# A change to a kernel

A Trainium2 kernel in raw Bass. Each change is traced through the code before it is run; then its result is given, and at the end why.

## The inputs

From the reference program:

~~~python
D_MODEL = 1024
BATCH = 1
SEQ = 512
DEPTH = 1
SSD_INNER = 2 * D_MODEL
SSD_HEAD_DIM = 64
SSD_HEADS = SSD_INNER // SSD_HEAD_DIM
SSD_GROUPS = 8
SSD_HEADS_PER_GROUP = SSD_HEADS // SSD_GROUPS
SSD_STATE = 128
SSD_CONV = 4
SSD_CHUNK = 128
SSD_CONV_DIM = SSD_INNER + 2 * SSD_GROUPS * SSD_STATE
SC_WIDTH = D_MODEL
SC_KERNEL = 3
N_EXPERTS = 64
TOP_K = 8
N_EXPERT_GROUPS = 8
TOPK_EXPERT_GROUPS = 4
D_EXPERT = 256
ROUTED_SCALE = 2.5
MOE_BLOCK = 128
LN_EPS = 1e-5
RMS_EPS = 1e-5
ALPHA = (2.0 * DEPTH) ** 0.25
BETA = (8.0 * DEPTH) ** -0.25
_IN_SIZES = (SSD_INNER, SSD_CONV_DIM, SSD_HEADS, SC_WIDTH, SC_WIDTH, SC_WIDTH, D_MODEL, D_MODEL)
IN_COLS = int(sum(_IN_SIZES))
IN_SPLITS = [int(v) for v in np.cumsum(_IN_SIZES)[:-1]]
DEPTH_2 = 2
N_MIXERS = 2
N_A = (DEPTH_2 + 1) // 2
N_B = DEPTH_2 // 2
A_HEADS = 16
A_QK_DIM = 64
A_V_DIM = 64
A_KV_RANK = 256
IDX_HEADS = 8
IDX_DIM = 64
TOPK_MAX = 256
A_IN = A_SPLITS[-1] + IDX_HEADS
B_HEADS = 8
B_HEAD_DIM = 64
def setup_inputs(seed=0):
    out = dict(first_inputs(seed))
    for name, value in second_inputs(seed + 1).items():
        if name != "x":
            out[name + "_2"] = value
    return out
def setup_inputs(seed=0):
    import zlib
    import numpy as np
    out = dict(_drawn_inputs(seed))
    spreads = {}
    factors = {'ssd_conv_b': 8.0,
     'ssd_D': 8.0,
     'ssd_norm_w': 3.74,
     'ada_b_2': 3.578,
     'a_kv_norm_2': 8.0,
     'b_subln_2': 8.0}
    for name, (base, spread) in spreads.items():
        noise = np.random.default_rng([zlib.crc32(name.encode()), seed]).standard_normal(out[name].shape)
        drawn = base * np.exp(spread * noise) if base else spread * noise
        out[name] = __import__('jax').numpy.asarray(drawn.astype(out[name].dtype))
    for name, factor in factors.items():
        out[name] = (out[name] * factor).astype(out[name].dtype)
    return out
~~~

## The kernel

This version passes the check below. Parts that the changes do not touch are left out, as marked.

~~~python
import math
from contextlib import ExitStack
import numpy as np
import concourse.bass as bass
from concourse import mybir
F32 = mybir.dt.float32
I32 = mybir.dt.int32
ALU = mybir.AluOpType
ACT = mybir.ActivationFunctionType
AX_X = mybir.AxisListType.X
P = 128
D = 1024
T = 512
KD = D // P
TT = T // P
NEG = -1e30
GONE = -3e38
FOUND = 1e30
NEWTON = 4
SSD_INNER = 2 * D
SSD_GROUPS = 8
SSD_HEADS = 32
HPG = SSD_HEADS // SSD_GROUPS
SSD_STATE = 128
HEAD = 64
GW = HPG * HEAD
# ... lines 27 to 36 left out
N_EXPERTS = 64
D_EXPERT = 256
FE = D_EXPERT // P
ROUTED_SCALE = 2.5
PER_TOKEN = 8
BLOCK = P
NBLK = 96
ADA_T = 2
EPS = 1e-5
ALPHA_1 = 2.0 ** 0.25
ALPHA_2 = 4.0 ** 0.25
KV_RANK = 256
# ... lines 49 to 53 left out
IDX_HEADS = 8
IDX_DIM = 64
TOPK = 128
REL_BUCKETS = 32
REL_MAX_DIST = 128
HEADS = 16
D_FF = 4 * D
NVEC = T + P
LAM_INIT = 0.8 - 0.6 * math.exp(-0.3 * 1)
def bucket_onehot():
    dist = T - 1 - np.arange(NVEC)
    n = np.maximum(dist, 0)
    exact = REL_BUCKETS // 2
    nf = np.maximum(n, 1).astype(np.float32)
    large = exact + (np.log(nf / np.float32(exact)) / np.float32(math.log(REL_MAX_DIST / exact))
                     * np.float32(REL_BUCKETS - exact)).astype(np.int32)
    bucket = np.where(n < exact, n, np.minimum(large, REL_BUCKETS - 1))
    bucket = np.where(dist < 0, REL_BUCKETS, bucket)
    return (np.arange(REL_BUCKETS + 1)[:, None] == bucket[None, :]).astype(np.float32)
def counting_rows():
    tokens = np.arange(P)[:, None] + P * np.arange(TT)[None, :]
    blocks = np.broadcast_to(np.arange(NBLK)[None, :], (P, NBLK))
    return np.concatenate([tokens, blocks], axis=1).astype(np.float32)
INDEX_P = dict(ckv_p=1, iw_p=2, ckv_T=3)
START_P = dict(pcol_T=1, bias_p=2)
DECAY_P = dict(dt_p=1, acs_p=2)
DECAY_V = dict(dt_abs=1, da_ready=2, dec_arg=3, dts_ready=4)
ROUTE_P = dict(router_p=1, counts_p=2, g2_p=3, ends_p=4, blk_p=5, rows_p=6)
ROUTE_V = dict(chosen=1, ends=2, slots=3, past_e=4, blk_e=5, row_i=6)
YG_IN = ("xg_in0", "xg_in1", "yg_in2", "yg_in3")
YG_PAST = (16 * NBLK // 2, 16 * NBLK // 2, 0, 0)
DSA_PAST = dict(pfree=24, proj=24, qkv=24, s_free=64, s=64, l=64, p=64, pn=64, tr=64 + 2, pT=64, pv=8,
                o_free=8, strip_free=8, strip_in=64)
NO_PAST = {name: 0 for name in DSA_PAST}
class Link:
    def __init__(self, eng, sem):
        self.eng, self.sem, self.base, self.k = eng, sem, 0, 0
    def mark(self, ins):
        self.k += 1
        ins.then_inc(self.sem, 1)
    def wait(self):
        self.eng.wait_ge(self.sem, self.base + self.k)
    def __call__(self, ins):
        self.mark(ins)
        self.wait()
    def enter(self, turn, each):
        self.start, self.each = self.base + self.k, each
        self.base, self.k = turn * each + self.start, 0
    def leave(self, turns):
        assert self.k == self.each, (self.k, self.each)
        self.base, self.k = self.start + turns * self.each, 0
class Slots:
    def __init__(self, stages, slots):
        self.at = {}
        fills, dmas = [0] * slots, [0] * slots
        for name, turns, units in stages:
            each_f, each_d = [0] * slots, [0] * slots
            entry = []
            for s, n in units:
                each_d[s] += n
                entry.append((s, fills[s] + each_f[s], dmas[s] + each_d[s]))
                each_f[s] += 1
            self.at[name] = [(s, f, each_f[s], d, each_d[s]) for s, f, d in entry]
            for s in range(slots):
                fills[s] += turns * each_f[s]
                dmas[s] += turns * each_d[s]
    def slot(self, name, u):
        return self.at[name][u][0]
    def free(self, name, u, turn):
        _, f, each, _, _ = self.at[name][u]
        return turn * each + (f + 1)
    def full(self, name, u, turn):
        _, _, _, d, each = self.at[name][u]
        return turn * (16 * each) + 16 * d
STAGES = [
    ("ada", 3, [(0, 1), (1, 1), (2, 1), (3, 1)]),
    ("short", 4, [(0, 3), (1, 3)]),
    ("ssd", 4, [(2, 3), (3, 1), (0, 3), (1, 1)]),
# ... lines 132 to 145 left out
INPUTS = [
# ... lines 147 to 153 left out
STOP = 99
DUMP = {}
def program(nc, a, onehot, counting, out):
    ctx = ExitStack()
    with ctx:
        def sb(name, shape):
            return ctx.enter_context(nc.sbuf_tensor(name, shape, F32))
        sems = {}
        def sem(name):
            if name not in sems:
                sems[name] = ctx.enter_context(nc.semaphore(name))
            return sems[name]
        w_in = a["w_in"][0].rearrange("(k p) n -> p k n", p=P)
        w_ada = a["w_ada"][0].rearrange("(k p) n -> p k n", p=P)
        w_ada_2 = a["ada_w_2"]
# ... lines 169 to 172 left out
        w_gate = a["w_gate"][0].rearrange("e (k p) n -> e p k n", p=P)
        w_up = a["w_up"][0].rearrange("e (k p) n -> e p k n", p=P)
        w_down = a["w_down"][0].rearrange("e (k p) n -> e p k n", p=P)
# ... lines 176 to 188 left out
        xhat_dram = nc.dram_tensor("xhat_dram", (T, D), F32, kind="Internal").ap()
        row_tok = nc.dram_tensor("row_tok", (NBLK * BLOCK, 1), F32, kind="Internal").ap()
        y_rows = nc.dram_tensor("y_rows", (NBLK * BLOCK, D), F32, kind="Internal").ap()
        g2_dram = nc.dram_tensor("g2_dram", (KD, P), F32, kind="Internal").ap()
        bias_dram = nc.dram_tensor("bias_dram", (HEADS, NVEC), F32, kind="Internal").ap()
        strips_dram = nc.dram_tensor("strips_dram", (HEADS, P, T), F32, kind="Internal").ap()
        xr = sb("xr", [P, TT, D])
        hT = sb("hT", [P, KD, T])
        W = sb("W", [P, 4, 4096])
        R = sb("R", [P, 20736])
# ... lines 199 to 201 left out
        ones = sb("ones", [P, P])
        prow = sb("prow", [P, 4, P])
        pcol = sb("pcol", [P, 4, P])
        mod = sb("mod", [P, 3 * 48])
        csil = sb("csil", [P, 16])
# ... lines 207 to 211 left out
        ps = ctx.enter_context(nc.psum_tensor("ps", [P, 8, 512], F32))
        def region(at, *shape):
            n = int(np.prod(shape))
            v = R[:, at:at + n]
            if len(shape) == 2:
                return v.rearrange("p (a b) -> p a b", a=shape[0])
            if len(shape) == 3:
                return v.rearrange("p (a b c) -> p a b c", a=shape[0], b=shape[1])
            return v
        def rows(v):
            return v.rearrange("(j p) -> j p", p=P)
# ... lines 223 to 234 left out
        PROWS = [64, 96, 128, 75]
# ... lines 236 to 241 left out
        ring = Slots(STAGES, 4)
        landed = [sem(f"landed{i}") for i in range(4)]
        used = [sem(f"used{i}") for i in range(4)]
        def unit(name, u, at, *shape):
            n = int(np.prod(shape))
            v = W[:, ring.slot(name, u), at:at + n]
            if len(shape) == 2:
                return v.rearrange("p (a b) -> p a b", a=shape[0])
            if len(shape) == 3:
                return v.rearrange("p (a b c) -> p a b c", a=shape[0], b=shape[1])
            return v
        def view(base, at, *shape):
            n = int(np.prod(shape))
            v = base[:, at:at + n]
            if len(shape) == 2:
                return v.rearrange("p (a b) -> p a b", a=shape[0])
            if len(shape) == 3:
                return v.rearrange("p (a b c) -> p a b c", a=shape[0], b=shape[1])
            return v
# ... lines 261 to 265 left out
        outT = view(R, 16384, KD, T)
# ... lines 267 to 278 left out
        scan = [view(R, 3072 + 96 * i, 96) for i in range(2)]
        nblk = view(R, 3264, N_EXPERTS)
        first = view(R, 3328, N_EXPERTS)
        past_e = view(R, 3392, NBLK)
        blk_e = view(R, 3488, NBLK)
        pendc = view(R, 3584, 1)
        g2r = view(R, 3600, P)
        key8 = view(R, 3728, TT, PER_TOKEN)
        mine = view(R, 6656, TT * PER_TOKEN, N_EXPERTS)
        xg = [view(R, 6656 + D * i, D) for i in range(2)]
        xT = view(R, 8704, KD, BLOCK)
        ybuf = [view(R, 9728 + D * i, D) for i in range(2)]
        row_i = view(R, 11776, NBLK)
# ... lines 292 to 297 left out
        adaw = view(R, 12288, KD, ADA_T * P)
# ... lines 299 to 301 left out
        adas = view(R, 16128, ADA_T * P)
# ... lines 303 to 346 left out
        dts = sb("dts", [P, 7, TT, SSD_HEADS])
        DT, DA, ACS, ODEC, DEC, CDEC, DSK = range(7)
        gs = [sb(f"gs{i}", [P, 7, TT, HPG]) for i in range(2)]
        dtw = sb("dtw", [P, 4, TT, SSD_HEADS])
        rowp = sb("rowp", [P, 3 * SSD_HEADS + N_EXPERTS])
        dtb, alog, dskip, rbias = (rowp[:, 0:32], rowp[:, 32:64], rowp[:, 64:96], rowp[:, 96:160])
        def spread(v, shape):
            return v.to_broadcast(shape)
        def on(n):
            return STOP >= n
        def slots(eng, proj, core, steps, links=None):
            def slot(pg, cg, par, turn):
                for k in range(steps):
                    if cg is not None:
                        core(k, cg, 1 - par)
                    if pg is not None:
                        proj(k, pg, par, turn)
# ... lines 364 to 376 left out
                def _(dve):
                    for n, v in enumerate((R, mod, dts, xr, hT)):
                        nc.vector.memset(v[tuple(slice(None) for _ in v.shape)], 0.0).then_inc(sem("dbg0"), 1)
                    dve.wait_ge(sem("dbg0"), 5)
        block = ctx.enter_context(nc.Block())
        @block.sync
        def _(sp):
            for i, (dst, src) in enumerate(small):
                sp.dma_start(dst, src).then_inc(sem("prow_in"), 16)
            sp.dma_start(xr[:, :, :], x_in).then_inc(sem("x_in"), 16)
            def fill(name, u, turn, *parts):
                s = ring.slot(name, u)
                sp.wait_ge(used[s], ring.free(name, u, turn))
                for dst, src in parts:
                    sp.dma_start(dst, src).then_inc(landed[s], 16)
            with sp.Fori(0, 3) as i:
                for u in range(4):
# ... lines 394 to 423 left out
            for u in range(2):
                fill("w_o", u, 0, (unit("w_o", u, 0, KD, 512), w_o[:, :, 512 * u:512 * u + 512]))
            sp.wait_ge(sem("ssd_y_T"), 2 * SSD_GROUPS)
            sp.dma_start(xr[:, :, :], x_in).then_inc(sem("x_in"), 16)
            if not on(6):
                return
            fill("shared", 0, 0, (unit("shared", 0, 0, KD, D_EXPERT), sh_gate[:, :, :]),
                 (unit("shared", 0, 2048, KD, D_EXPERT), sh_up[:, :, :]))
            fill("shared", 1, 0, (unit("shared", 1, 0, FE, D), sh_down[:, :, :]))
            sp.wait_ge(sem("xhat_out"), 16)
            sp.wait_ge(sem("route_v"), ROUTE_V["blk_e"])
            with sp.Fori(0, NBLK // 2) as i:
                for u in range(2):
                    e = sp.value_load(blk_e[0:1, bass.ds(i * 2 + u, 1)].bitcast(I32), min_val=0,
                                      max_val=N_EXPERTS - 1)
                    fill("moe", 2 * u, i,
                         (unit("moe", 2 * u, 0, KD, D_EXPERT), w_gate[e]),
                         (unit("moe", 2 * u, 2048, KD, D_EXPERT), w_up[e]))
                    fill("moe", 2 * u + 1, i, (unit("moe", 2 * u + 1, 0, FE, D), w_down[e]))
                    if u == 0:
                        sp.wait_ge(sem("ada_sum"), i + 13)
                        src = bass.AP(w_ada_2.tensor, ((i * 43) >> 10) * (D * 6 * D - 6 * D) + i * (ADA_T * P),
                                      [[6 * D, P], [P * 6 * D, KD], [1, ADA_T * P]])
                        sp.dma_start(adaw, src).then_inc(sem("adaw_in"), 16)
            if not on(8):
                return
            fill("index", 0, 0,
                 (unit("index", 0, 0, KD, KV_RANK), a_w_in[:, :, CKV0:CKV0 + KV_RANK]),
                 (unit("index", 0, 2048, KD, IDX_HEADS), a_w_in[:, :, IW0:IW0 + IDX_HEADS]),
                 (unit("index", 0, 2112, KD, P)[:, :, 0:IDX_DIM], a_w_in[:, :, IK0:IK0 + IDX_DIM]),
# ... lines 454 to 465 left out
            def mlp(layer):
                with sp.Fori(0, 2) as i:
                    for u in range(4):
                        fill(f"up{layer}", u, i, (unit(f"up{layer}", u, 0, KD, 512),
                                                  mlp_w1[layer][:, :, bass.ds(i * 2048 + u * 512, 512)]))
                with sp.Fori(0, 2) as i:
                    for u in range(4):
                        fill(f"down{layer}", u, i, (unit(f"down{layer}", u, 0, D_FF // P, P),
                                                    mlp_w2[layer][:, :, bass.ds(i * 512 + u * P, P)]))
# ... lines 475 to 489 left out
            for t in range(TT):
                sp.wait_ge(sem("res_x"), 5 * TT + t + 1)
                sp.dma_start(out_v[:, t, :], xr[:, t, :]).then_inc(sem("out_done"), 16)
            sp.wait_ge(sem("out_done"), 16 * TT)
# ... lines 494 to 523 left out
            def gains(n, g, b, sem_name, count):
                pool.wait_ge(sem(sem_name), count)
                pool.dma_start(lngb[:, 0, :], g.partition_broadcast(P)).then_inc(sem("ln_in"), 16)
                pool.dma_start(lngb[:, 1, :], b.partition_broadcast(P)).then_inc(sem("ln_in"), 16)
# ... lines 528 to 561 left out
                    pool.wait_ge(sem("moe_x_p"), i * 2 + (u + 1))
# ... lines 563 to 571 left out
            pool.wait_ge(sem("moe_x_p"), 2 + NBLK)
# ... lines 573 to 581 left out
            def strips(past):
                with pool.Fori(0, 4) as i:
                    for u in range(2):
                        c = i * 2 + u
                        pool.wait_ge(sem("att_strip_free"), c + 1 + past["strip_free"])
                        src = strips_dram[bass.ds(c * 2, 2)].rearrange("h q s -> q h s")
                        pool.dma_start(strip[u], src).then_inc(sem(f"strip_in{u}"), 16)
# ... lines 589 to 599 left out
        def _(pe):
# ... lines 601 to 603 left out
            def have(name, u, turn=0):
                pe.wait_ge(landed[ring.slot(name, u)], ring.full(name, u, turn))
            def spent(ins, name, u):
                ins.then_inc(used[ring.slot(name, u)], 1)
# ... lines 608 to 619 left out
                    pe.wait_ge(sem("ada_sum"), i * 4 + (u + 1))
# ... lines 621 to 624 left out
            def to_T(n, src, src_ready, base=0):
                for t in range(TT):
                    pe.wait_ge(sem(src_ready), base + t + 1)
                    for k in range(KD):
                        last = nc.tensor.transpose(ps[:, k, t * P:(t + 1) * P],
                                                   src[:, t, k * P:(k + 1) * P], ident[:, :])
                last.then_inc(sem("hT_turned"), 1)
# ... lines 632 to 763 left out
            def project(n, name, rhs, ready, count):
                pe.wait_ge(sem(ready), count)
                for u in range(2):
                    have(name, u)
                    w = unit(name, u, 0, KD, 512)
                    for j in range(4):
                        for k in range(KD):
                            last = mm(ps[:, 4 * u + j, :], w[:, k, j * P:(j + 1) * P], rhs[:, k, :],
                                      start=(k == 0), stop=(k == KD - 1))
                        if j < 3:
                            last.then_inc(sem("branch_p"), 1)
                    spent(last, name, u)
            def from_T(n, src):
                pe.wait_ge(sem("branch_ready"), (n + 1) * KD)
                for t in range(TT):
                    for k in range(KD):
                        last = nc.tensor.transpose(ps[:, 2 * t + k // 4, (k % 4) * P:(k % 4 + 1) * P],
                                                   src[:, k, t * P:(t + 1) * P], ident[:, :])
                    last.then_inc(sem("res_b"), 1)
# ... lines 783 to 812 left out
            last.then_inc(sem("route_p"), 1)
            nc.tensor.transpose(ps[0:KD, 3, 0:P], mod[:, 40:48], ident[:, :]).then_inc(sem("route_p"), 1)
            have("shared", 1)
            pe.wait_ge(sem("sh_h"), FE)
            w = unit("shared", 1, 0, FE, D)
            for d in range(KD):
# ... lines 819 to 826 left out
            pe.wait_ge(sem("route_v"), ROUTE_V["ends"])
            nc.tensor.transpose(ps[0:N_EXPERTS, 2, 0:P], scan[0][:, 32:96], ident[:, :]).then_inc(sem("route_p"), 1)
            pe.wait_ge(sem("route_v"), ROUTE_V["past_e"])
            mm(ps[:, 2, 0:NBLK], ones[0:N_EXPERTS, :], past_e[0:N_EXPERTS, :], start=True, stop=True).then_inc(sem("route_p"), 1)
            pe.wait_ge(sem("rows_out"), 16 * TT * PER_TOKEN + 16)
            pe.wait_ge(sem("route_v"), ROUTE_V["blk_e"])
            nc.tensor.transpose(ps[:, 2, 0:NBLK], rowt[0:NBLK, :], ident[0:NBLK, 0:NBLK]).then_inc(sem("route_p"), 1)
            def turn_rows(u, turn):
                pe.wait_ge(sem(f"xg_in{u}"), turn * 16 + 16)
                for k in range(KD):
                    last = nc.tensor.transpose(ps[:, k // 4, (k % 4) * P:(k % 4 + 1) * P], xg[u][:, k * P:(k + 1) * P],
                                               ident[:, :])
                last.then_inc(sem("moe_x_p"), 1)
            def block_ada(i):
                pe.wait_ge(sem("ada_sum"), i + 14)
                for j in range(ADA_T):
                    mm(ps[:, 3, 256 + j:257 + j], adas[:, j * P:(j + 1) * P], ones[:, 0:1], start=True, stop=True)
            def block_gu(u, turn, ada=None):
                b = turn * 2 + u
                if not (isinstance(b, int) and b == 0):
                    pe.wait_ge(sem("moe_h"), b)
                if ada is not None:
                    block_ada(ada)
                have("moe", 2 * u, turn)
                pe.wait_ge(sem("moe_x"), turn * (2 * KD) + KD * (u + 1))
                w = unit("moe", 2 * u, 0, 2, KD, D_EXPERT)
                for n in range(2):
                    for f in range(FE):
                        for k in range(KD):
                            last = mm(ps[:, 2 + n, f * BLOCK:(f + 1) * BLOCK], w[:, n, k, f * P:(f + 1) * P],
                                      xT[:, k, :], start=(k == 0), stop=(k == KD - 1))
                    if n == 0:
                        last.then_inc(sem("moe_g"), 1)
                spent(last, "moe", 2 * u)
            def block_down(u, turn):
                have("moe", 2 * u + 1, turn)
                pe.wait_ge(sem("moe_h"), turn * 2 + (u + 1))
                for n in range(2):
                    pe.wait_ge(sem(f"moe_y{n}"), turn * 2 + (u + 1))
                w = unit("moe", 2 * u + 1, 0, FE, D)
                for n in range(2):
                    for f in range(FE):
                        last = mm(ps[:, 4 + 2 * u + n, :], he[u][:, f, :], w[:, f, 512 * n:512 * n + 512],
                                  start=(f == 0), stop=(f == FE - 1))
                spent(last, "moe", 2 * u + 1)
            pe.wait_ge(sem("sh_free"), KD)
            turn_rows(0, 0)
            block_gu(0, 0)
            with pe.Fori(0, NBLK // 2 - 1) as i:
                turn_rows(1, i)
                block_down(0, i)
                block_gu(1, i, ada=i)
                turn_rows(0, i + 1)
                block_down(1, i)
                block_gu(0, i + 1)
            turn_rows(1, NBLK // 2 - 1)
            block_down(0, NBLK // 2 - 1)
            block_gu(1, NBLK // 2 - 1, ada=NBLK // 2 - 1)
            block_down(1, NBLK // 2 - 1)
            for n in range(2):
                pe.wait_ge(sem(f"moe_y{n}"), 2 + NBLK)
            pe.wait_ge(sem("moe_h"), NBLK)
            from_T(1, outT)
            if not on(8):
                return
# ... lines 892 to 1077 left out
        def _(act):
            A = nc.scalar.activation
# ... lines 1080 to 1092 left out
            def to_T(n, scale, bias):
                act.wait_ge(sem("hT_turned"), n + 1)
                for k in range(KD):
                    A(hT[:, k, :], ps[:, k, :], ACT.Identity, scale=scale[:, k:k + 1],
                      bias=bias[:, k:k + 1]).then_inc(sem("hT_ready"), 1)
# ... lines 1098 to 1171 left out
            def evac(n, name, dst, scale):
                for k in range(KD):
                    u, j = k // 4, k % 4
                    if j < 3:
                        act.wait_ge(sem("branch_p"), 6 * n + 3 * u + j + 1)
                    else:
                        act.wait_ge(used[ring.slot(name, u)], ring.free(name, u, 0) + 1)
                    A(dst[:, k, :], ps[:, k, :], ACT.Copy, scale=scale[:, k:k + 1]).then_inc(sem("branch_ready"), 1)
            if not on(5):
# ... lines 1181 to 1193 left out
            for d in range(KD):
                if d < KD - 1:
                    act.wait_ge(sem("sh_d"), d + 1)
                else:
                    act.wait_ge(used[1], ring.free("shared", 1, 0) + 1)
                A(outT[:, d, :], ps[:, 4 + d % 4, :], ACT.Copy, scale=mod[:, 40 + d:41 + d]).then_inc(sem("sh_free"), 1)
            def block_x(u, turn):
                act.wait_ge(sem("moe_x_p"), turn * 2 + (u + 3))
                for k in range(KD):
                    A(xT[:, k, :], ps[:, k // 4, (k % 4) * P:(k % 4 + 1) * P], ACT.Identity,
                      scale=mod[:, 32 + k:33 + k], bias=mod[:, 24 + k:25 + k]).then_inc(sem("moe_x"), 1)
            def block_tanh(u, turn):
                act.wait_ge(sem("moe_g"), turn * 2 + (u + 1))
                A(tge, ps[:, 2, 0:FE * BLOCK], ACT.Tanh, scale=0.5).then_inc(sem("moe_t"), 1)
            def block_y(u, turn):
                act.wait_ge(sem(f"y_out{u}"), turn * 16 + 16)
                act.wait_ge(used[ring.slot("moe", 2 * u + 1)], ring.free("moe", 2 * u + 1, turn) + 1)
                A(ybuf[u][:, 0:512], ps[:, 4 + 2 * u, :], ACT.Copy).then_inc(sem("moe_y0"), 1)
                for n in range(2):
                    act.wait_ge(sem(f"moe_y{n}"), turn * 2 + (u + 3))
                act.dma_start(y_rows[bass.ds(turn * (2 * BLOCK) + u * BLOCK, BLOCK), :], ybuf[u]).then_inc(
                    sem(f"y_out{u}"), 16)
            block_x(0, 0)
            block_tanh(0, 0)
            with act.Fori(0, NBLK // 2 - 1) as i:
                block_x(1, i)
                block_y(0, i)
                block_tanh(1, i)
                block_x(0, i + 1)
                block_y(1, i)
                block_tanh(0, i + 1)
            block_x(1, NBLK // 2 - 1)
            block_y(0, NBLK // 2 - 1)
            block_tanh(1, NBLK // 2 - 1)
            block_y(1, NBLK // 2 - 1)
            act.wait_ge(sem("sh_free"), KD)
            act.sem_inc(sem("branch_ready"), KD)
            if not on(8):
                return
            to_T(2, mod[:, 56:64], mod[:, 48:56])
            act.wait_ge(sem("index_p"), INDEX_P["ckv_p"])
# ... lines 1235 to 1237 left out
            act.sem_inc(sem("ckv_sq"), 1)
            act.wait_ge(used[ring.slot("index", 0)], ring.free("index", 0, 0) + 1)
            A(ikT, ps[:, 3, :], ACT.Copy).then_inc(sem("iqk"), 1)
            for j in range(4):
                if j < 3:
                    act.wait_ge(sem("iq_p"), j + 1)
                else:
                    act.wait_ge(used[ring.slot("index", 1)], ring.free("index", 1, 0) + 1)
                A(iqT[:, j, :], ps[:, 4 + j, :], ACT.Copy).then_inc(sem("iqk"), 1)
            act.wait_ge(sem("ckv_rstd"), 1)
# ... lines 1248 to 1266 left out
                def proj(k, g, par, turn):
                    n = {2: 0, 8: 1, 11: 2}.get(k)
                    if k == 5 and dsa:
                        act.wait_ge(sem("uk_p"), g + 1)
                        A(ukT[:, :, :].rearrange("p r c -> p (r c)"), ps[:, 6, 0:KV_RANK],
                          ACT.Copy).then_inc(sem("uk_T"), 1)
                    if n is not None:
                        act.wait_ge(sem("att_proj"), g * 3 + (n + 1) + past["proj"])
                        A(qkv[par][:, n, :], ps[:, 5 + n, :], ACT.Copy).then_inc(sem("att_qkv"), 1)
                    if k == 11:
                        act.wait_ge(sem("att_qkv"), g * 3 + 3 + past["qkv"])
                        act.sem_inc(sem("att_pfree"), 3)
# ... lines 1279 to 1316 left out
            def mlp(layer):
# ... lines 1318 to 1329 left out
                with act.Fori(0, 2) as i:
                    for u in range(4):
                        act.wait_ge(used[u], ring.free(name, u, i) + 1)
                        A(outT[:, bass.ds(i * 4 + u, 1), :], ps[:, u, :], ACT.Copy,
                          scale=mod[:, bass.ds(i * 4 + (m0 + 40 + u), 1)]).then_inc(sem("branch_ready"), 1)
            mlp(0)
            if not on(10):
# ... lines 1337 to 1344 left out
        def _(dve):
            V = nc.vector
            link = Link(dve, sem("dve_link"))
# ... lines 1348 to 1356 left out
            def root(r, v, tmp):
                link(V.tensor_scalar(r.bitcast(I32), v.bitcast(I32), -0.5, float(0x5F3759DF), ALU.mult, ALU.add))
                for _ in range(NEWTON):
                    link(V.tensor_tensor(tmp, r, r, ALU.mult))
                    link(V.scalar_tensor_tensor(tmp, tmp, -0.5, v, ALU.mult, ALU.mult))
                    link(V.scalar_tensor_tensor(r, tmp, 1.5, r, ALU.add, ALU.mult))
            def layer_norm(t, src, dst):
                for h in range(2):
                    link.mark(V.bn_stats(stats[:, t, 6 * h:6 * h + 6], src[:, t, 512 * h:512 * h + 512]))
                link.wait()
                link(V.bn_aggr(mv[:, t, :], stats[:, t, :]))
                link(V.tensor_scalar(rtmp[:, 0, t:t + 1], mv[:, t, 1:2], EPS, None, ALU.add))
                root(rstd[:, t:t + 1], rtmp[:, 0, t:t + 1], rtmp[:, 1, t:t + 1])
                return V.tensor_scalar(dst[:, t, :], src[:, t, :], mv[:, t, 0:1], rstd[:, t:t + 1],
                                       ALU.subtract, ALU.mult)
            dve.wait_ge(sem("x_in"), 16)
            for t in range(TT):
                layer_norm(t, xr, xhat).then_inc(sem("ln0_x"), 1)
            dve.wait_ge(sem("pcol_ready"), 1)
            dve.wait_ge(sem("c_tanh"), 1)
            link(V.scalar_tensor_tensor(csil[:, :], csil[:, :], 1.0, pcol[:, 0, 0:16], ALU.add, ALU.mult))
            V.tensor_scalar(csil[:, :], csil[:, :], 0.5, None, ALU.mult).then_inc(sem("csil"), 1)
            link.mark(V.tensor_scalar(pcol[:, 2, :], pcol[:, 2, :], 0.5, None, ALU.mult))
            link(V.tensor_scalar(conv_b, conv_b, 0.5, None, ALU.mult))
            dve.wait_ge(sem("lam_in"), 16)
            for n in range(2):
                link(V.tensor_tensor(lamb[:, 2 * n, :], lamb[:, 2 * n, :], lamb[:, 2 * n + 1, :], ALU.mult))
                link(V.reduce_sum(lamv[:, n:n + 1], lamb[:, 2 * n, :], AX_X))
# ... lines 1385 to 1389 left out
            def weigh(dst, w, c):
                for k in range(KD):
                    if k == 0:
                        ins = V.tensor_scalar(dst, w[:, k, :], c[:, k:k + 1], None, ALU.mult)
                    else:
                        ins = V.scalar_tensor_tensor(dst, w[:, k, :], c[:, k:k + 1], dst, ALU.mult, ALU.add)
                    link(ins)
                dve.sem_inc(sem("ada_sum"), 1)
            with dve.Fori(0, 3) as i:
                link.enter(i, 4 * KD + 1)
                for u in range(4):
                    dve.wait_ge(landed[ring.slot("ada", u)], ring.full("ada", u, i))
                    weigh(ada0[u], unit("ada", u, 0, KD, 512), csil[:, 0:KD])
                    dve.sem_inc(used[ring.slot("ada", u)], 1)
# ... lines 1404 to 1412 left out
            dve.sem_inc(sem("ada_sum"), 1)
# ... lines 1414 to 1463 left out
            def ssd_silu(k, g, par):
                dst = xsT[:, k, :] if k < 2 else bcT[par][:, k - 2, :]
                dve.wait_ge(sem("ssd_tanh"), g * 4 + (k + 1))
                V.scalar_tensor_tensor(dst, th[:, k % 2, :], 1.0, acc[:, k % 2, :], ALU.add,
                                       ALU.mult).then_inc(sem("ssd_silu"), 1)
# ... lines 1469 to 1490 left out
            def per_head(n, par, t=None):
                if t is None:
                    v = gs[par][:, n, :, :].rearrange("p t h -> p (t h)")
                    return v.unsqueeze(2).to_broadcast([P, TT * HPG, HEAD])
                return gs[par][:, n, t, :].unsqueeze(2).to_broadcast([P, HPG, HEAD])
# ... lines 1496 to 1573 left out
            def residual(n, alpha, more=None):
                dve.wait_ge(sem("ln_in"), 32 * (n + 1))
                for t in range(TT):
                    dve.wait_ge(sem("res_b"), TT * n + t + 1)
                    link(V.scalar_tensor_tensor(xr[:, t, :], xr[:, t, :], alpha,
                                                ps[:, 2 * t:2 * t + 2, :].rearrange("p b c -> p (b c)"),
                                                ALU.mult, ALU.add))
                    if more is not None:
                        link(V.tensor_tensor(xr[:, t, :], xr[:, t, :], more[:, t, :], ALU.add))
                    link(layer_norm(t, xr, xr))
                    link(V.tensor_tensor(xr[:, t, :], xr[:, t, :], lngb[:, 0, :], ALU.mult))
                    V.tensor_tensor(xr[:, t, :], xr[:, t, :], lngb[:, 1, :], ALU.add).then_inc(sem("res_x"), 1)
# ... lines 1586 to 1631 left out
            for f in range(FE):
# ... lines 1633 to 1635 left out
                else:
                    dve.wait_ge(used[0], ring.free("shared", 0, 0) + 1)
                link(V.scalar_tensor_tensor(tg[:, f, :], tg[:, f, :], 1.0, ps[:, 4 + 2 * f, :], ALU.add, ALU.mult))
                link(V.scalar_tensor_tensor(hexp[:, f, :], tg[:, f, :], 0.5, ps[:, 5 + 2 * f, :], ALU.mult, ALU.mult))
# ... lines 1640 to 1645 left out
            for m in range(1, TT):
                link(V.scalar_tensor_tensor(nblk, total, float(BLOCK * m), nblk, ALU.is_gt, ALU.add))
            link(V.tensor_copy(scan[0][:, 32:96], nblk))
            for m in range(6):
                src, dst, s = scan[m % 2], scan[1 - m % 2], 1 << m
                link(V.tensor_tensor(dst[:, 32:96], src[:, 32:96], src[:, 32 - s:96 - s], ALU.add))
            dve.sem_inc(sem("route_v"), 1)
            link(V.tensor_tensor(first, scan[0][:, 32:96], nblk, ALU.subtract))
            link(V.tensor_scalar(first, first, float(BLOCK), None, ALU.mult))
            link(V.tensor_tensor(e3(1), ps[:, 1, 0:TT * N_EXPERTS].rearrange("p (t e) -> p t e", t=TT),
                                 first.unsqueeze(1).to_broadcast([P, TT, N_EXPERTS]), ALU.add))
            link(V.tensor_tensor(e2(1), e2(1), e2(2), ALU.mult))
            for t in range(TT):
# ... lines 1659 to 1672 left out
                    link.mark(V.scalar_tensor_tensor(mine[:, PER_TOKEN * t + j, :], rt[:, 1, t, :], key8[:, t, j:j + 1],
                                                     rt[:, 5, t, :], ALU.is_equal, ALU.mult))
            link.wait()
            link(V.reduce_sum(gate8.rearrange("p t j -> p (t j)"), mine, AX_X))
            dve.wait_ge(sem("route_p"), ROUTE_P["rows_p"])
            V.tensor_copy(row_i.bitcast(I32), ps[:, 2, 0:NBLK]).then_inc(sem("route_v"), 1)
            def block_h(u, turn, ada=None):
                dve.wait_ge(sem("moe_t"), turn * 2 + (u + 1))
                link(V.scalar_tensor_tensor(tge, tge, 1.0, ps[:, 2, 0:FE * BLOCK], ALU.add, ALU.mult))
                dve.wait_ge(used[ring.slot("moe", 2 * u)], ring.free("moe", 2 * u, turn) + 1)
                if ada is not None:
                    link(V.tensor_tensor(mod[:, bass.ds(ada * ADA_T + 48, ADA_T)], ps[:, 3, 256:256 + ADA_T],
                                         pcol[:, 1, bass.ds(ada * ADA_T, ADA_T)], ALU.add))
                V.tensor_tensor(he[u].rearrange("p f b -> p (f b)"), tge, ps[:, 3, 0:FE * BLOCK],
                                ALU.mult).then_inc(sem("moe_h"), 1)
            def block_y(u, turn):
                dve.wait_ge(sem(f"y_out{u}"), turn * 16 + 16)
                dve.wait_ge(used[ring.slot("moe", 2 * u + 1)], ring.free("moe", 2 * u + 1, turn) + 1)
                V.tensor_copy(ybuf[u][:, 512:1024], ps[:, 5 + 2 * u, :]).then_inc(sem("moe_y1"), 1)
            block_h(0, 0)
            with dve.Fori(0, NBLK // 2 - 1) as i:
                link.enter(i, 3 + KD)
                dve.wait_ge(sem("adaw_in"), i * 16 + 16)
                weigh(adas, adaw, csil[:, 8:16])
                block_y(0, i)
                block_h(1, i, ada=i)
                block_y(1, i)
                block_h(0, i + 1)
                link.leave(NBLK // 2 - 1)
            dve.wait_ge(sem("adaw_in"), 16 * (NBLK // 2))
            weigh(adas, adaw, csil[:, 8:16])
            block_y(0, NBLK // 2 - 1)
            block_h(1, NBLK // 2 - 1, ada=NBLK // 2 - 1)
            block_y(1, NBLK // 2 - 1)
            for c in (56, 80, 104, 128):
                link.mark(V.tensor_scalar(mod[:, c:c + 16], mod[:, c:c + 16], 1.0, None, ALU.add))
            link.wait()
            dve.sem_inc(sem("moe_out"), 1)
            dve.wait_ge(sem("g2_moved"), 32)
            for n in range(TT * PER_TOKEN):
# ... lines 1713 to 1760 left out
                def proj(k, g, par, turn):
                    pass
# ... lines 1763 to 1807 left out
            def mlp(layer):
                with dve.Fori(0, 2) as i:
                    for n in range(16):
                        dve.wait_ge(sem("up_free"), i * 16 + (32 * layer + n + 1 + 8))
                        v = h1T[:, bass.ds(i * 16 + n, 1), :]
                        V.tensor_tensor(v, v, v, ALU.mult).then_inc(sem("up_squared"), 1)
                residual(3 + 2 * layer, ALPHA_2)
# ... lines 1815 to 1822 left out
        DUMP.update( xr=xr, hT=hT, R=R, mod=mod, pcol=pcol, dts=dts)
def kernel(**inputs):
# ... lines 1825 to 1828 left out
    for name in INPUTS:
        v = np.ascontiguousarray(inputs[name])
        arrays["in_" + name] = v
        aps[name] = nc.dram_tensor("in_" + name, v.shape, F32, kind="ExternalInput").ap()
    arrays["bucket_onehot"] = bucket_onehot()
    onehot = nc.dram_tensor("bucket_onehot", arrays["bucket_onehot"].shape, F32, kind="ExternalInput").ap()
    arrays["counting"] = counting_rows()
    counting = nc.dram_tensor("counting", (P, TT + NBLK), F32, kind="ExternalInput").ap()
    out = nc.dram_tensor("out", (1, T, D), F32, kind="ExternalOutput").ap()
# ... lines 1838 to 1841 left out
~~~

## The check

Each version is built for the chip and then run in the instruction-level simulator with its race detector on. The run must end, and the outputs must be finite and agree with the reference within bounds. A version can fail by a data race, a semaphore race, a deadlock, NaN or inf, wrong values, a read of memory that it has not written, or a refusal by the build. The simulator fills memory that was never written with NaN and refuses most reads of bytes that still belong to an earlier tile.

## Change 1, to the kernel above

~~~diff
--- before.py
+++ after.py
@@ -105,6 +105,7 @@
 class Slots:
     def __init__(self, stages, slots):
         self.at = {}
+        self.dmas = {name: [n for _, n in units] for name, _, units in stages}
         fills, dmas = [0] * slots, [0] * slots
         for name, turns, units in stages:
             each_f, each_d = [0] * slots, [0] * slots
@@ -122,6 +123,9 @@
     def free(self, name, u, turn):
         _, f, each, _, _ = self.at[name][u]
         return turn * each + (f + 1)
+    def before(self, name, u):
+        _, _, _, d, each = self.at[name][u]
+        return 16 * d - 16 * self.dmas[name][u]
     def full(self, name, u, turn):
         _, _, _, d, each = self.at[name][u]
         return turn * (16 * each) + 16 * d
@@ -282,6 +286,8 @@
         past_e = view(R, 3392, NBLK)
         blk_e = view(R, 3488, NBLK)
         pendc = view(R, 3584, 1)
+        spare = view(R, 3585, 1)
+        spare_i = view(R, 3586, 1)
         g2r = view(R, 3600, P)
         key8 = view(R, 3728, TT, PER_TOKEN)
         mine = view(R, 6656, TT * PER_TOKEN, N_EXPERTS)
@@ -350,6 +356,9 @@
         dtw = sb("dtw", [P, 4, TT, SSD_HEADS])
         rowp = sb("rowp", [P, 3 * SSD_HEADS + N_EXPERTS])
         dtb, alog, dskip, rbias = (rowp[:, 0:32], rowp[:, 32:64], rowp[:, 64:96], rowp[:, 96:160])
+        LAST = NBLK // 2 - 1
+        def with_rows(eng, i):
+            return i * 2 + 3 >= eng.value_load(spare_i[0:1, 0:1].bitcast(I32), min_val=0, max_val=NBLK)
         def spread(v, shape):
             return v.to_broadcast(shape)
         def on(n):
@@ -432,19 +441,40 @@
             fill("shared", 1, 0, (unit("shared", 1, 0, FE, D), sh_down[:, :, :]))
             sp.wait_ge(sem("xhat_out"), 16)
             sp.wait_ge(sem("route_v"), ROUTE_V["blk_e"])
-            with sp.Fori(0, NBLK // 2) as i:
-                for u in range(2):
-                    e = sp.value_load(blk_e[0:1, bass.ds(i * 2 + u, 1)].bitcast(I32), min_val=0,
-                                      max_val=N_EXPERTS - 1)
-                    fill("moe", 2 * u, i,
-                         (unit("moe", 2 * u, 0, KD, D_EXPERT), w_gate[e]),
-                         (unit("moe", 2 * u, 2048, KD, D_EXPERT), w_up[e]))
-                    fill("moe", 2 * u + 1, i, (unit("moe", 2 * u + 1, 0, FE, D), w_down[e]))
-                    if u == 0:
-                        sp.wait_ge(sem("ada_sum"), i + 13)
-                        src = bass.AP(w_ada_2.tensor, ((i * 43) >> 10) * (D * 6 * D - 6 * D) + i * (ADA_T * P),
-                                      [[6 * D, P], [P * 6 * D, KD], [1, ADA_T * P]])
-                        sp.dma_start(adaw, src).then_inc(sem("adaw_in"), 16)
+            def fill_gu(u, turn):
+                e = sp.value_load(blk_e[0:1, bass.ds(turn * 2 + u, 1)].bitcast(I32), min_val=0,
+                                  max_val=N_EXPERTS - 1)
+                fill("moe", 2 * u, turn,
+                     (unit("moe", 2 * u, 0, KD, D_EXPERT), w_gate[e]),
+                     (unit("moe", 2 * u, 2048, KD, D_EXPERT), w_up[e]))
+            def fill_down(u, turn):
+                e = sp.value_load(blk_e[0:1, bass.ds(turn * 2 + u, 1)].bitcast(I32), min_val=0,
+                                  max_val=N_EXPERTS - 1)
+                fill("moe", 2 * u + 1, turn, (unit("moe", 2 * u + 1, 0, FE, D), w_down[e]))
+            def fill_ada(i):
+                sp.wait_ge(sem("ada_sum"), i + 13)
+                src = bass.AP(w_ada_2.tensor, ((i * 43) >> 10) * (D * 6 * D - 6 * D) + i * (ADA_T * P),
+                              [[6 * D, P], [P * 6 * D, KD], [1, ADA_T * P]])
+                sp.dma_start(adaw, src).then_inc(sem("adaw_in"), 16)
+            fill_gu(0, 0)
+            sp.wait_ge(landed[ring.slot("moe", 0)], ring.full("moe", 0, 0))
+            for n in range(1, 4):
+                sp.wait_ge(landed[ring.slot("moe", n)], ring.before("moe", n))
+            with sp.Fori(0, LAST) as i:
+                fill_ada(i)
+                with sp.If(with_rows(sp, i)):
+                    fill_down(0, i)
+                    fill_gu(1, i)
+                    fill_down(1, i)
+                    fill_gu(0, i + 1)
+                with sp.Else():
+                    for n, turn in ((1, i), (2, i), (3, i), (0, i + 1)):
+                        sp.wait_ge(used[ring.slot("moe", n)], ring.free("moe", n, turn))
+                        sp.sem_inc(landed[ring.slot("moe", n)], 16 * ring.dmas["moe"][n])
+            fill_ada(LAST)
+            fill_down(0, LAST)
+            fill_gu(1, LAST)
+            fill_down(1, LAST)
             if not on(8):
                 return
             fill("index", 0, 0,
@@ -840,7 +870,9 @@
             def block_ada(i):
                 pe.wait_ge(sem("ada_sum"), i + 14)
                 for j in range(ADA_T):
-                    mm(ps[:, 3, 256 + j:257 + j], adas[:, j * P:(j + 1) * P], ones[:, 0:1], start=True, stop=True)
+                    last = mm(ps[:, 3, 256 + j:257 + j], adas[:, j * P:(j + 1) * P], ones[:, 0:1],
+                              start=True, stop=True)
+                return last
             def block_gu(u, turn, ada=None):
                 b = turn * 2 + u
                 if not (isinstance(b, int) and b == 0):
@@ -872,17 +904,28 @@
             pe.wait_ge(sem("sh_free"), KD)
             turn_rows(0, 0)
             block_gu(0, 0)
-            with pe.Fori(0, NBLK // 2 - 1) as i:
-                turn_rows(1, i)
-                block_down(0, i)
-                block_gu(1, i, ada=i)
-                turn_rows(0, i + 1)
-                block_down(1, i)
-                block_gu(0, i + 1)
-            turn_rows(1, NBLK // 2 - 1)
-            block_down(0, NBLK // 2 - 1)
-            block_gu(1, NBLK // 2 - 1, ada=NBLK // 2 - 1)
-            block_down(1, NBLK // 2 - 1)
+            with pe.Fori(0, LAST) as i:
+                with pe.If(with_rows(pe, i)):
+                    turn_rows(1, i)
+                    block_down(0, i)
+                    block_gu(1, i, ada=i)
+                    turn_rows(0, i + 1)
+                    block_down(1, i)
+                    block_gu(0, i + 1)
+                with pe.Else():
+                    pe.wait_ge(sem("moe_x"), i * (2 * KD) + KD)
+                    pe.wait_ge(sem("xg_in1"), i * 16 + 16)
+                    pe.wait_ge(sem("xg_in0"), i * 16 + 32)
+                    pe.sem_inc(sem("moe_x_p"), 2)
+                    pe.wait_ge(sem("moe_h"), i * 2 + 1)
+                    spent(block_ada(i), "moe", 2)
+                    pe.sem_inc(sem("moe_g"), 2)
+                    for n in (0, 1, 3):
+                        pe.sem_inc(used[ring.slot("moe", n)], 1)
+            turn_rows(1, LAST)
+            block_down(0, LAST)
+            block_gu(1, LAST, ada=LAST)
+            block_down(1, LAST)
             for n in range(2):
                 pe.wait_ge(sem(f"moe_y{n}"), 2 + NBLK)
             pe.wait_ge(sem("moe_h"), NBLK)
@@ -1215,17 +1258,28 @@
                     sem(f"y_out{u}"), 16)
             block_x(0, 0)
             block_tanh(0, 0)
-            with act.Fori(0, NBLK // 2 - 1) as i:
-                block_x(1, i)
-                block_y(0, i)
-                block_tanh(1, i)
-                block_x(0, i + 1)
-                block_y(1, i)
-                block_tanh(0, i + 1)
-            block_x(1, NBLK // 2 - 1)
-            block_y(0, NBLK // 2 - 1)
-            block_tanh(1, NBLK // 2 - 1)
-            block_y(1, NBLK // 2 - 1)
+            with act.Fori(0, LAST) as i:
+                with act.If(with_rows(act, i)):
+                    block_x(1, i)
+                    block_y(0, i)
+                    block_tanh(1, i)
+                    block_x(0, i + 1)
+                    block_y(1, i)
+                    block_tanh(0, i + 1)
+                with act.Else():
+                    act.wait_ge(sem("moe_x_p"), i * 2 + 5)
+                    act.sem_inc(sem("moe_x"), 2 * KD)
+                    act.wait_ge(sem("moe_g"), i * 2 + 3)
+                    act.sem_inc(sem("moe_t"), 2)
+                    act.sem_inc(sem("moe_y0"), 2)
+                    for u in range(2):
+                        act.wait_ge(sem(f"y_out{u}"), i * 16 + 16)
+                        act.dma_start(y_rows[bass.ds(i * (2 * BLOCK) + u * BLOCK, BLOCK), :],
+                                      outT[:, 0:2, :].rearrange("p k c -> p (k c)")).then_inc(sem(f"y_out{u}"), 16)
+            block_x(1, LAST)
+            block_y(0, LAST)
+            block_tanh(1, LAST)
+            block_y(1, LAST)
             act.wait_ge(sem("sh_free"), KD)
             act.sem_inc(sem("branch_ready"), KD)
             if not on(8):
@@ -1375,7 +1429,7 @@
             dve.wait_ge(sem("pcol_ready"), 1)
             dve.wait_ge(sem("c_tanh"), 1)
             link(V.scalar_tensor_tensor(csil[:, :], csil[:, :], 1.0, pcol[:, 0, 0:16], ALU.add, ALU.mult))
-            V.tensor_scalar(csil[:, :], csil[:, :], 0.5, None, ALU.mult).then_inc(sem("csil"), 1)
+            link(V.tensor_scalar(csil[:, :], csil[:, :], 0.5, None, ALU.mult))
             link.mark(V.tensor_scalar(pcol[:, 2, :], pcol[:, 2, :], 0.5, None, ALU.mult))
             link(V.tensor_scalar(conv_b, conv_b, 0.5, None, ALU.mult))
             dve.wait_ge(sem("lam_in"), 16)
@@ -1649,6 +1703,9 @@
             for m in range(6):
                 src, dst, s = scan[m % 2], scan[1 - m % 2], 1 << m
                 link(V.tensor_tensor(dst[:, 32:96], src[:, 32:96], src[:, 32 - s:96 - s], ALU.add))
+            link(V.tensor_scalar(spare, scan[0][:, 95:96], -1.0, float(NBLK), ALU.mult, ALU.add))
+            link.mark(V.tensor_copy(spare_i.bitcast(I32), spare))
+            link(V.tensor_scalar(scan[0][:, 32:96], scan[0][:, 32:96], spare, None, ALU.add))
             dve.sem_inc(sem("route_v"), 1)
             link(V.tensor_tensor(first, scan[0][:, 32:96], nblk, ALU.subtract))
             link(V.tensor_scalar(first, first, float(BLOCK), None, ALU.mult))
@@ -1676,13 +1733,15 @@
             link(V.reduce_sum(gate8.rearrange("p t j -> p (t j)"), mine, AX_X))
             dve.wait_ge(sem("route_p"), ROUTE_P["rows_p"])
             V.tensor_copy(row_i.bitcast(I32), ps[:, 2, 0:NBLK]).then_inc(sem("route_v"), 1)
+            def add_ada(i):
+                link(V.tensor_tensor(mod[:, bass.ds(i * ADA_T + 48, ADA_T)], ps[:, 3, 256:256 + ADA_T],
+                                     pcol[:, 1, bass.ds(i * ADA_T, ADA_T)], ALU.add))
             def block_h(u, turn, ada=None):
                 dve.wait_ge(sem("moe_t"), turn * 2 + (u + 1))
                 link(V.scalar_tensor_tensor(tge, tge, 1.0, ps[:, 2, 0:FE * BLOCK], ALU.add, ALU.mult))
                 dve.wait_ge(used[ring.slot("moe", 2 * u)], ring.free("moe", 2 * u, turn) + 1)
                 if ada is not None:
-                    link(V.tensor_tensor(mod[:, bass.ds(ada * ADA_T + 48, ADA_T)], ps[:, 3, 256:256 + ADA_T],
-                                         pcol[:, 1, bass.ds(ada * ADA_T, ADA_T)], ALU.add))
+                    add_ada(ada)
                 V.tensor_tensor(he[u].rearrange("p f b -> p (f b)"), tge, ps[:, 3, 0:FE * BLOCK],
                                 ALU.mult).then_inc(sem("moe_h"), 1)
             def block_y(u, turn):
@@ -1690,20 +1749,30 @@
                 dve.wait_ge(used[ring.slot("moe", 2 * u + 1)], ring.free("moe", 2 * u + 1, turn) + 1)
                 V.tensor_copy(ybuf[u][:, 512:1024], ps[:, 5 + 2 * u, :]).then_inc(sem("moe_y1"), 1)
             block_h(0, 0)
-            with dve.Fori(0, NBLK // 2 - 1) as i:
+            with dve.Fori(0, LAST) as i:
                 link.enter(i, 3 + KD)
                 dve.wait_ge(sem("adaw_in"), i * 16 + 16)
                 weigh(adas, adaw, csil[:, 8:16])
-                block_y(0, i)
-                block_h(1, i, ada=i)
-                block_y(1, i)
-                block_h(0, i + 1)
-                link.leave(NBLK // 2 - 1)
-            dve.wait_ge(sem("adaw_in"), 16 * (NBLK // 2))
+                with dve.If(with_rows(dve, i)):
+                    block_y(0, i)
+                    block_h(1, i, ada=i)
+                    block_y(1, i)
+                    block_h(0, i + 1)
+                link.k = KD
+                with dve.Else():
+                    dve.wait_ge(sem("moe_t"), i * 2 + 3)
+                    dve.wait_ge(used[ring.slot("moe", 2)], ring.free("moe", 2, i) + 1)
+                    add_ada(i)
+                    dve.sem_inc(sem("dve_link"), 2)
+                    link.k += 2
+                    dve.sem_inc(sem("moe_h"), 2)
+                    dve.sem_inc(sem("moe_y1"), 2)
+                link.leave(LAST)
+            dve.wait_ge(sem("adaw_in"), 16 * (LAST + 1))
             weigh(adas, adaw, csil[:, 8:16])
-            block_y(0, NBLK // 2 - 1)
-            block_h(1, NBLK // 2 - 1, ada=NBLK // 2 - 1)
-            block_y(1, NBLK // 2 - 1)
+            block_y(0, LAST)
+            block_h(1, LAST, ada=LAST)
+            block_y(1, LAST)
             for c in (56, 80, 104, 128):
                 link.mark(V.tensor_scalar(mod[:, c:c + 16], mod[:, c:c + 16], 1.0, None, ALU.add))
             link.wait()
~~~

### Trace

1. Hunks in order.
- `Slots`: adds `dmas` and `before`, Python arithmetic only.
- Views: `spare` and `spare_i` at R columns 3585 and 3586.
- `LAST = 47` and `with_rows`: condition `i*2 + 3 >= spare`, read on each engine.
- SP: one first fill, waits on `landed`, then If/Else per trip.
- PE: `block_ada` returns its last matmul; If/Else touching `moe_x_p`, `moe_g`, `used`, bank 3.
- ACT: If/Else touching `moe_x`, `moe_t`, `moe_y0`, `y_out0/1`, and DMAs from `outT` to `y_rows`.
- DVE: `csil` written under `link`, its own semaphore increment gone; spare computed and `scan[0]` shifted; `add_ada`; If/Else touching `dve_link`, `moe_h`, `moe_y1`.

2. `before` and the views. For a slot used once in a stage, `16 * d - 16 * self.dmas[name][u]` is the total landed before the stage. `pendc` ends at 3585 and `g2r` starts at 3600, so 3585 and 3586 lie in a gap of the printed views. R does not grow.

3. Routing shift. Six scan steps end in `scan[0]` (m=5 has src scan[1]), so column 95 is the total block count. `spare` = 96 - total, waited by `link`. The marked `tensor_copy` to `spare_i` is covered by the next `link`, whose wait counts both. Only then does `dve.sem_inc(sem("route_v"), 1)` run. A [P,1] fp32 pointer scalar is legal on VectorE, as the Trainium skill's Vector page states. `first` is taken from the shifted ends, so real blocks occupy spare..95 and slots move with them. PE's transpose for block experts reads the shifted ends after ROUTE_V["ends"]. A leading empty block lies below every end, so it should count zero past experts; the lines forming `past_e` are partly left out.

4. Does each engine read `spare_i` after its write? SP waits `route_v` at 5. PE waits `ends` and `blk_e`. DVE waited on `link`. ACT reads it after `block_x(0, 0)`, whose `moe_x_p` wait needs PE's `turn_rows(0, 0)`, issued after PE's `route_v` wait. All ordered.

5. Which blocks are skipped? A trip is skipped when 2i+3 < spare, so blocks 2i to 2i+2 are empty. The condition is monotone: skips first, runs after. Take spare 40: i=18 has 39 < 40, skipped; i=19 has 41, run. Trip 19 does `block_down(0, 19)` on block 38, whose `he[0]` is stale from block 0. Block 38 < 40 is empty, so no token gathers it. Block 40 is produced by `block_gu(0, 20)` in trip 19. Trip 46 has 95; 4096 assignments make at least 32 blocks, so spare is at most 64 and trip 46 runs. `gu(0, LAST)` is therefore real.

6. PE and ACT counts. The base of `moe_x_p` is 2, as "2 + NBLK" and `u + 3` show. Entering skip i it is 2i+3; +2 gives 2i+5, what ACT waits. Pool's gather of block 2i+2 needs 2i+3, so `xg_in0 >= 16i+32` can be met without this increment. The later gather into xg[1] needs 2i+4, after PE has seen xg_in1 complete. No buffer is overwritten while a gather is in flight, and there is no cycle.

7. Could a sequencer increment overtake an engine one? The skill says TensorE's sequencer waits only for dispatch. In trip 0 PE first waits `moe_x >= 8`, which needs ACT's wait for the transposes' increment. It then waits `moe_h >= 1`, which needs `moe_g` 1, `moe_t` 1 and `used` of unit 0. So `sem_inc(moe_g, 2)` and the `used` increments follow their predecessors. ACT's `moe_x` increment follows PE having seen the eight earlier ones; its `moe_t` increment follows a `moe_g` that depended on `moe_h`. Slot 1's shared use is behind `sh_free >= KD`. That suspicion closes for these counters.

8. Bank 3. `block_ada(i)` writes columns 256..257 after `moe_h >= 2i+1`. For i=0 that is after `block_h(0, 0)` read bank 3; for i=1 DVE has added 2, after `add_ada(0)` was waited through `link`. DVE reads only after `used` of unit 2 reaches `free + 1`, attached to the last matmul by `spent`. No two engines meet in the bank. DVE rewrites `adas` after the same wait, so the operand is safe too.

9. DVE link. After `weigh` k = 8. The If side adds 2 in `block_h(1)` and 1 in `block_h(0)`: 11. `link.k = KD` emits nothing. The Else side adds one waited `add_ada` and `sem_inc(dve_link, 2)`: 11. `leave` checks 3+KD = 11. Both branches advance the hardware semaphore by 11. `moe_h` after skip i is 2i+3, what PE's next trip asks.

10. SP. `fill_gu(0, 0)` is waited to `full`, and the other slots to `before`, so no DMA increment is in flight when a skip's `sem_inc` comes. Skips add 16*dmas (32 or 16), as `full` advances per turn. In skip i the wait for unit 0 at turn i+1 needs turn i consumed: `block_gu(0, 0)` for i=0, PE's Else of trip i-1 later. First run trip 19: `landed` for unit 1 becomes `full` only after the real DMA. PE waits `have` there, so it does not read an unfilled slot.

11. Deadlock by the new fill order? Trip i of SP: ada, down0, gu1, down1, gu0(i+1). PE's order in a trip is down0, gu1, down1, gu0(i+1), the same. `fill_ada(i)` waits `ada_sum >= i+13`, met by weigh i-1, which needs only `adaw_in` and DVE's previous trip. That trip's `block_h(0, i)` needs gu0(i), already filled in SP's trip i-1. No cycle.

12. ACT's DMAs. `outT[:, 0:2, :]` merges to 128 x 1024, matching the `y_rows` slice. ACT wrote `outT` earlier; is that complete? The `moe_x_p` wait depends on PE's `sh_free >= KD`, so yes. `y_out{u}` is waited at 16i+16 before each increment of 16, so one DMA is in flight per semaphore. The last ones are waited by `block_y(u, LAST)`. The data is finite and lands in empty blocks.

13. `moe_y0` and `moe_y1` gain 2 per skip on the engines that count them in the run branch. In the first run trip j, ACT waits 2j+u+3 after its own increment: base 2 + 2j + u + 1. PE waits 2j+u+1. Consistent.

14. `csil`. No printed line waits on `sem("csil")`; lines 1385 to 1389 and other stretches are left out, so an unseen waiter cannot be excluded. On the printed code the `link` wait orders the write before `weigh`, and the later Fori bases come from `base + k`, which absorb the extra count.

15. Weighing. No printed count or order fails. The riskiest new access is bank 3 written by `block_ada` in the Else with no weight matmuls around it; it closes with `pe.wait_ge(sem("moe_h"), i * 2 + 1)` on one side and DVE's `used` wait on the other. What remains open is an unseen `csil` waiter and the builder's handling of a register comparison in `If`. The forecast is a pass.

Verdict before the run: it passes the check (chance of passing: 77 in 100).

### Result

The version passed the check.

## Why change 1 passed

A near version failed with a semaphore race:

~~~text
SemaphoreRace: Activation (I-5723) increments semaphore 237:moe_t from 1 to 3 and is not ordered after DVE (I-9575)'s wait for it >= 1, which can be met by Activation (I-5634) (incremented it to 1) and also by this update: on hardware the wait may pass after either.
~~~

From that version to this one:

~~~diff
--- before.py
+++ after.py
@@ -469,5 +469,6 @@
                     fill_gu(0, i + 1)
                 with sp.Else():
-                    for n in range(4):
+                    for n, turn in ((1, i), (2, i), (3, i), (0, i + 1)):
+                        sp.wait_ge(used[ring.slot("moe", n)], ring.free("moe", n, turn))
                         sp.sem_inc(landed[ring.slot("moe", n)], 16 * ring.dmas["moe"][n])
             fill_ada(LAST)
@@ -913,4 +914,5 @@
                     block_gu(0, i + 1)
                 with pe.Else():
+                    pe.wait_ge(sem("moe_x"), i * (2 * KD) + KD)
                     pe.wait_ge(sem("xg_in1"), i * 16 + 16)
                     pe.wait_ge(sem("xg_in0"), i * 16 + 32)
@@ -1266,9 +1268,13 @@
                     block_tanh(0, i + 1)
                 with act.Else():
+                    act.wait_ge(sem("moe_x_p"), i * 2 + 5)
                     act.sem_inc(sem("moe_x"), 2 * KD)
+                    act.wait_ge(sem("moe_g"), i * 2 + 3)
                     act.sem_inc(sem("moe_t"), 2)
                     act.sem_inc(sem("moe_y0"), 2)
                     for u in range(2):
-                        act.sem_inc(sem(f"y_out{u}"), 16)
+                        act.wait_ge(sem(f"y_out{u}"), i * 16 + 16)
+                        act.dma_start(y_rows[bass.ds(i * (2 * BLOCK) + u * BLOCK, BLOCK), :],
+                                      outT[:, 0:2, :].rearrange("p k c -> p (k c)")).then_inc(sem(f"y_out{u}"), 16)
             block_x(1, LAST)
             block_y(0, LAST)
@@ -1755,4 +1761,5 @@
                 link.k = KD
                 with dve.Else():
+                    dve.wait_ge(sem("moe_t"), i * 2 + 3)
                     dve.wait_ge(used[ring.slot("moe", 2)], ring.free("moe", 2, i) + 1)
                     add_ada(i)
~~~

The riskiest place is the skipped trip, where the sequencers raise semaphores without doing the blocks' work. The near version's message shows it. ACT raised `moe_t` from 1 to 3 with nothing ordering that after DVE's wait for `>= 1`, which is `block_h(0, 0)`'s. The rule comes from the message: a wait must not be satisfiable both by its intended increment and by another that is ordered neither after the wait nor after that increment.

The passing version puts `act.wait_ge(sem("moe_g"), i * 2 + 3)` before `act.sem_inc(sem("moe_t"), 2)`. For i = 0 that wait needs 3. `block_gu(0, 0)` gives 1, and the other 2 come from PE's `pe.sem_inc(sem("moe_g"), 2)`, which follows `pe.wait_ge(sem("moe_h"), i * 2 + 1)`. `moe_h` reaches 1 only at the end of `block_h(0, 0)`, after DVE's `moe_t` wait has passed. The increment to 3 is therefore ordered behind that wait.

Later trips repeat the chain. DVE's new `dve.wait_ge(sem("moe_t"), i * 2 + 3)` stands before its `moe_h` increment of 2, so the next increment of `moe_t` follows that wait as well. The two quoted PE lines stand in both versions; without ACT's `moe_g` wait they did not bind ACT's increment. The chip outcome is not run.

The trace in hindsight. The forecast was right. Step 7 decided it, with its words on ACT: "its `moe_t` increment follows a `moe_g` that depended on `moe_h`".

Step 11 is off by one. It says "That trip's `block_h(0, i)` needs gu0(i), already filled in SP's trip i-1". The trip before weigh i-1 is DVE's trip i-2, which ends with `block_h(0, i-1)` and needs gu0(i-1), filled in SP's trip i-2. No cycle arises either way.

Step 12 says "The last ones are waited by `block_y(u, LAST)`". The last skipped trip's DMAs are waited on by the first run trip's `block_y`, at latest trip 31 since `spare` is at most 64, while `LAST` is 47.

Steps 3 and 14 rested partly on left-out lines. The pass settles for the simulator the unseen `csil` waiter and the builder's handling of `If`.

To carry over. When a skipped branch replaces work by bulk semaphore increments, check for each increment that something orders it after every earlier wait on that semaphore which it could also satisfy, or after the increments which that wait counts.
